# A change to a kernel

A Trainium2 kernel in raw Bass. Each change is traced through the code before it is run; then its result is given, and at the end why.

## The inputs

From the reference program:

~~~python
D_MODEL = 1024
BATCH = 1
SEQ = 256
DEPTH = 2
N_EVEN = (DEPTH + 1) // 2
N_ODD = DEPTH // 2
HEAD_DIM = 64
A_Q_HEADS = D_MODEL // 128
A_KV_HEADS = A_Q_HEADS // 4
A_GROUP = A_Q_HEADS // A_KV_HEADS
A_WIDTH = A_Q_HEADS * HEAD_DIM
KV_WIDTH = A_KV_HEADS * HEAD_DIM
WINDOW = 128
BLOCK = 128
ROPE_THETA = 10000.0
NEG_INF = -1e30
B_GROUPS = D_MODEL // 128
B_GROUP_DIM = 64
B_WIDTH = B_GROUPS * B_GROUP_DIM
CHUNK = 128
IN_WIDTH = A_WIDTH + 2 * KV_WIDTH + 2 * B_WIDTH
MIX_WIDTH = A_WIDTH + B_WIDTH
S5_GROUP = 16
S5_GROUPS = D_MODEL // S5_GROUP
S5_STATE = 64
D_FF = ((8 * D_MODEL // 3 + 127) // 128) * 128
N_EXPERTS = 8
TOP_K = 2
ALPHA = (2.0 * DEPTH) ** 0.25
BETA = (8.0 * DEPTH) ** -0.25
LN_EPS = 1e-5
kernel_name = 'hybrid_window_gqa_gmlp_s5_moe_encoder'
~~~

The reference program's inputs, by name, type and shape:

~~~text
x: float32 [1, 256, 1024]
ln_g: float32 [2, 2, 1024]
ln_b: float32 [2, 2, 1024]
mix_w_in: float32 [1, 1024, 1792]
attn_sink: float32 [1, 8]
sgu_w: float32 [1, 8, 128, 128]
sgu_b: float32 [1, 8, 128]
sgu_ln_g: float32 [1, 8, 64]
sgu_ln_b: float32 [1, 8, 64]
mix_w_out: float32 [1, 1024, 1024]
ffn_w_gate: float32 [1, 1024, 2816]
ffn_w_up: float32 [1, 1024, 2816]
ffn_w_down: float32 [1, 2816, 1024]
s5_lam_re: float32 [1, 2, 64, 64]
s5_lam_im: float32 [1, 2, 64, 64]
s5_log_dt: float32 [1, 2, 64]
s5_b_re: float32 [1, 2, 64, 64, 16]
s5_b_im: float32 [1, 2, 64, 64, 16]
s5_c_re: float32 [1, 2, 64, 16, 64]
s5_c_im: float32 [1, 2, 64, 16, 64]
s5_d: float32 [1, 64, 16]
glu_w_val: float32 [1, 1024, 1024]
glu_w_gate: float32 [1, 1024, 1024]
router_w: float32 [1, 1024, 8]
moe_w_gate: float32 [1, 8, 1024, 2816]
moe_w_up: float32 [1, 8, 1024, 2816]
moe_w_down: float32 [1, 8, 2816, 1024]
~~~

## The kernel

This version passes the check below. Parts that the changes do not touch are left out, as marked.

~~~python
import math
from contextlib import ExitStack
import numpy as np
import concourse.bass as bass
from concourse import mybir
P = 128
D = 1024
KT = D // P
SEQ = 256
MT = SEQ // P
HQ, HKV, HD = 8, 2, 64
QK = (HQ + HKV) * HD
# ... lines 13 to 15 left out
IN_W = Z0 + 512
PROJ_N = IN_W // 4
G = 8
FF = 2816
FC = 256
# ... lines 21 to 34 stand in the diff
L, NC, CG, PS = 8, 32, 16, 64
PR = 4
NT = KT * PR * 2
# ... lines 38 to 43 stand in the diff
AX = mybir.AxisListType
DEBUG = ()
class Steps:
    def __init__(self, eng, sem):
        self.eng, self.sem, self.n, self.offset = eng, sem, 0, 0
# ... lines 49 to 54 left out
        self.offset = i * per_turn
# ... lines 56 to 58 left out
        self.offset = 0
def build(nc, a, out):
    with ExitStack() as ctx:
        def sem(name):
# ... lines 63 to 69 stand in the diff
        lnp = sbuf("lnp", [2, D])
# ... lines 71 to 90 stand in the diff
                self.at = 0
            def __call__(self, *shape):
# ... lines 93 to 135 left out
        xl = res[:].rearrange("z a (j f) -> z a j f", j=L)
# ... lines 137 to 139 left out
        S = r(2, NC + 1, 2, KT * PR)
        Sz = r(2, 2, KT * PR, 2, NC)
        prod = sg[:].rearrange("z a b -> z (a b)")
# ... lines 143 to 148 left out
        names = """const_in x_in win_in wout_in lamdt_in s5_in eye_in
            act_step dve_step pool_step
            s5_ready s5_free bz_ready w1t_ps w1_sb kgen_ps kext_sb s5_bz s5_w1t s5_w2 s5_kx w1_out kx_out
# ... lines 152 to 175 stand in the diff
            sp.dma_start(lamdt, a["s5_lamdt"]).then_inc(s["lamdt_in"], 16)
            sp.dma_start(ident[:], a["ident"]).then_inc(s["eye_in"], 16)
            for dst, n in ((Bp, "s5_b"), (Cp, "s5_c")):
                sp.dma_start(dst.rearrange("z a b c d e -> z (a b c d e)"), a[n]).then_inc(s["s5_in"], 16)
# ... lines 180 to 188 stand in the diff
                           (cs.rearrange("z a b c -> z (a b c)"), "cossin"),
                           (sink, "sink"), (sgln.rearrange("z a b -> z (a b)"), "sgln")):
# ... lines 191 to 224 stand in the diff
        def s5_loads(pool):
            pool.wait_ge(s["x2_out"], 16)
            xk = x2_d.rearrange("(n j) (k f) -> k n j f", j=L, f=P)
            for k in range(KT):
                pool.dma_start(xl[NC * (k % 4):NC * (k % 4 + 1), k // 4], xk[k]).then_inc(s[f"xk_in{k // 4}"], 16)
            for k in range(2 * KT):
# ... lines 231 to 234 left out
                src = w1_d[k] if k < KT else w2_d[k - KT]
# ... lines 236 to 242 left out
        def _(pool):
# ... lines 244 to 256 left out
            for n in range(4):
                if n:
                    pool.wait_ge(s["ln_out"], 2 * n)
                if n == 2:
                    pool.dma_start(x2_d.rearrange("(m p) d -> p m d", p=P), x_tok[:]).then_inc(s["x2_out"], 16)
                for j, what in enumerate(("ln_g", "ln_b")):
# ... lines 263 to 327 stand in the diff
                pe.wait_ge(s["yt_sb"], k - 1)
            for i in range(L):
                mm = pe.transpose(ps[:, k % 2, i * NC:(i + 1) * NC], yk[0:NC, k % 2, i, :], ident[0:NC, 0:NC])
# ... lines 331 to 337 stand in the diff
                if not first:
                    pe.wait_ge(s["s5_kx"], k)
                for d in range(2):
                    for p in range(PR):
                        for ri in range(2):
                            mm = pe.matmul(ps[32 * p:32 * p + 32, 4 + d, 0:P],
# ... lines 344 to 350 left out
                for t in range(16):
                    mm = pe.transpose(ps[:, t // 4, (t % 4) * P:(t % 4 + 1) * P],
                                      w1t[:, t // 8, t % 8].rearrange("z a b -> z (a b)"), ident[:])
                    if t % 4 == 3:
                        mm.then_inc(s["w1t_ps"], 1)
# ... lines 356 to 358 left out
            def turn_x(ready, count):
                for t in range(4):
                    m, half = t // 2, t % 2
# ... lines 362 to 367 stand in the diff
                    mm.then_inc(s["xT_ps"], 1)
                pe_turns[0] += 1
            pe_turns = [0]
            turn_x("x_in", 0)
            pe.wait_ge(s["xT_sb"], 4)
            pe.wait_ge(s["win_in"], 16)
            pe.wait_ge(s["w1_sb"], 4 * KT)
            pe.wait_ge(s["s5_kx"], KT)
            for m in range(MT):
                for n in range(4):
                    for k in range(KT):
                        mm = pe.matmul(bank(4 * m + n, PROJ_N), xT[:, k, m * P:(m + 1) * P],
# ... lines 380 to 420 left out
            for hd in range(HQ):
                pe.wait_ge(s["pT_sb"], hd + 1)
                o = HD * (hd % 2)
                for kt in range(2):
                    v = hsb[:, kt, V0 + (hd // 4) * HD:V0 + (hd // 4 + 1) * HD]
                    mm = pe.matmul(ps[o:o + HD, 6 + hd // 4, (hd // 2 % 2) * SEQ:(hd // 2 % 2 + 1) * SEQ],
                                   v, pT[:, hd, kt, :], start=kt == 0, stop=kt == 1)
            mm.then_inc(s["pv_ps"], 1)
            pe.wait_ge(s["wout_in"], 16)
            pe.wait_ge(s["attn_ok"], 4)
            for m in range(MT):
                for n in range(2):
                    for k in range(KT):
                        mm = pe.matmul(bank(2 * m + n), mixT[:, k, m * P:(m + 1) * P],
# ... lines 435 to 444 stand in the diff
                    pe.wait_ge(s["ln_out"], 4)
                if k >= 2:
                    pe.wait_ge(s["u_sb"], k - 1)
                o = NC * (k % 4)
                for g in range(8):
                    mm = pe.transpose(ps[:, 4 + k % 2, g * NC:(g + 1) * NC],
# ... lines 451 to 467 left out
            for k in range(KT):
# ... lines 469 to 475 left out
                for p in range(PR):
# ... lines 477 to 485 left out
                    for g2 in range(2):
                        mm = pe.matmul(ps[o + 32 * g2:o + 32 * g2 + 32, 4 + k % 2, col],
                                       U[:, 8 * k + 2 * p + g2, :], Tb[:, k % 2, 2 * p + g2, :],
                                       start=False, stop=True, skip_group_check=True)
                mm.then_inc(s["y_ps"], 1)
                if k >= 1:
                    turn_y(pe, k - 1)
# ... lines 493 to 506 stand in the diff
            pe.wait_ge(s["xT_sb"], 12)
            for m in range(MT):
                for k in range(KT):
# ... lines 510 to 528 stand in the diff
                     ps[:, k % 2, 0:SEQ].rearrange("z (i n) -> z i n", i=L)).then_inc(s["yt_sb"], 1)
        @block.scalar
        def _(act):
            def s5_tables_act(k, first):
                if not first:
                    act.wait_ge(s["w1_out"], 16 * k)
                for t in range(4):
                    act.wait_ge(s["w1t_ps"], 4 * k + t + 1)
                    act.copy(w1[:, 4 * t:4 * t + 4].rearrange("z a b -> z (a b)"), bank(t)).then_inc(s["w1_sb"], 1)
            s5_tables_act(0, True)
            with act.Fori(1, KT) as k:
                s5_tables_act(k, False)
            def copy_xT(turn):
# ... lines 542 to 548 stand in the diff
            for m in range(MT):
                for n in range(4):
                    act.wait_ge(s["proj_ps"], 4 * m + n + 1)
                    act.copy(hsb[:, m, n * PROJ_N:(n + 1) * PROJ_N], bank(4 * m + n, PROJ_N)).then_inc(s["proj_sb"], 1)
            act.wait_ge(s["proj_sb"], 8)
            for m in range(MT):
                act.activation(hsb[:, m, U0:IN_W], hsb[:, m, U0:IN_W], ACT.Gelu_apprx_tanh).then_inc(s["gelu_ok"], 1)
# ... lines 556 to 574 left out
            for j in range(2):
                act.copy(mixT[:, 2 * j:2 * j + 2].rearrange("z a b -> z (a b)"), bank(6 + j)).then_inc(s["attn_ok"], 1)
            def norm_sqrt(n):
                for m in range(MT):
                    act.wait_ge(s["ln_var"], 1 + 2 * n + m + 1)
# ... lines 580 to 587 stand in the diff
                act.copy(U[:, 8 * k:8 * k + 8].rearrange("z a b -> z (a b)"), ps[:, 4 + k % 2, 0:8 * NC]).then_inc(s["u_sb"], 1)
            for k in range(KT):
                act.wait_ge(s["wk_used"], k + 1)
                for d in range(2):
                    src = ps[:, 6 + k % 2, d * 256:(d + 1) * 256].rearrange("z (r p n) -> z n r p", r=2, p=PR)
                    act.copy(S[:, d, 1 - d:NC + 1 - d, :, k * PR:(k + 1) * PR], src).then_inc(s["s_sb"], 1)
            for k in range(KT):
# ... lines 595 to 599 left out
                for q in range(4):
                    src = ps[32 * q:32 * q + 32, 4 + k % 2, 0:2 * P].rearrange("z (h i c) -> z i h c", h=2, i=L)
                    dst = yk[0:NC, k % 2].rearrange("z i (h q c) -> z i h q c", h=2, q=4)[:, :, :, q, :]
# ... lines 603 to 606 left out
            for c in range(GLU_CH):
                for m in range(MT):
                    act.wait_ge(s["glu_ps"], 2 * c + m + 1)
                    if c:
                        act.wait_ge(s["glu_z"], 2 * c - 1 + m)
                    act.activation(sg[:, m, :], ps[:, m, FC:2 * FC], ACT.Sigmoid).then_inc(s["glu_sig"], 1)
            norm_sqrt(2)
# ... lines 614 to 626 stand in the diff
            step = Steps(dve, s["dve_step"])
            def tt(o, x, y, op):
                step(dve.tensor_tensor(o, x, y, op))
            def ts(o, x, s1, s2, op0, op1=None):
                step(dve.tensor_scalar(o, x, s1, s2, op0, op1) if op1 is not None
                     else dve.tensor_scalar(o, x, s1, None, op0))
            def stt(o, x, sc, y, op0, op1):
                step(dve.scalar_tensor_tensor(o, x, sc, y, op0, op1))
            MUL, ADD, SUB_ = ALU.mult, ALU.add, ALU.subtract
# ... lines 636 to 868 left out
            def norm(n, add_rest):
                for m in range(MT):
                    add_rest(m)
                    for x in range(2):
                        step(dve.bn_stats(stats[:, m, x, :], res[:, m, x * 512:(x + 1) * 512]))
                    step(dve.bn_aggr(mv[:, m, :], stats[:, m].rearrange("z a b -> z (a b)")))
                    ts(ln_s[:, m, 0:1], mv[:, m, 1:2], EPS, None, ADD)
                    dve.sem_inc(s["ln_var"], 1)
                for m in range(MT):
                    dve.wait_ge(s["ln_std"], 1 + 2 * n + m + 1)
                    refine(ln_s[:, m, 2:3], ln_s[:, m, 1:2], ln_s[:, m, 0:1], ln_s[:, m, 3:4])
                    dve.wait_ge(s["ln_p"], 32 * (n + 1))
                    ts(res[:, m], res[:, m], mv[:, m, 0:1], ln_s[:, m, 2:3], SUB_, MUL)
                    tt(res[:, m], res[:, m], lnp[:, 0], MUL)
                    step(dve.tensor_tensor(x_tok[:, m], res[:, m], lnp[:, 1], ADD))
                    dve.sem_inc(s["ln_out"], 1)
            def rest_of(sem_name, count):
                def add(m):
                    if m == 0 or sem_name == "op_ps":
                        dve.wait_ge(s[sem_name], count(m))
                    for n in range(2):
                        stt(res[:, m, n * 512:(n + 1) * 512], x_tok[:, m, n * 512:(n + 1) * 512], ALPHA,
                            bank(2 * m + n), MUL, ADD)
# ... lines 892 to 900 stand in the diff
                dve.sem_inc(s["xg_ok"], 1)
            step(dve.memset(Sz.rearrange("z a b c d e -> z (a b c d e)"), 0.0))
# ... lines 903 to 931 left out
            tpf, m1, m2 = rt[:, :, 24:32], rt[:, :, 32:40], rt[:, :, 40:48]
# ... lines 933 to 938 left out
            dve.sem_inc(s["rt_ps"], 1)
            dve.wait_ge(s["rt_ps"], 3)
            ts(rt[:, :, 2:3], rt[:, :, 1:2], 1.0, None, ADD)
# ... lines 942 to 963 stand in the diff
    c = np.ascontiguousarray
    def by_k(w):
        return c(w.reshape(-1, P, w.shape[1]).transpose(1, 0, 2).reshape(P, -1))
# ... lines 967 to 975 stand in the diff
    o["ln_g"], o["ln_b"] = c(g["ln_g"].reshape(4, D)), c(g["ln_b"].reshape(4, D))
    o["sguT"] = c(g["sgu_w"][0].transpose(2, 0, 1).reshape(P, G * P))
    o["sgub"] = c(g["sgu_b"][0].T)
    o["sgln"] = c(np.concatenate([g["sgu_ln_g"][0].reshape(1, -1), g["sgu_ln_b"][0].reshape(1, -1)], axis=1))
    o["sink"] = c(g["attn_sink"])
# ... lines 981 to 987 stand in the diff
    o["s5_c"] = c(np.stack([groups(g[n][0]).transpose(3, 5, 1, 0, 2, 4) for n in ("s5_c_re", "s5_c_im")], axis=2).reshape(P, -1))
    ldt = np.broadcast_to(g["s5_log_dt"][0][:, :, None], (2, 64, PS))
    o["s5_lamdt"] = c(np.stack([groups(v).transpose(3, 4, 1, 0, 2) for v in (g["s5_lam_re"][0], g["s5_lam_im"][0], ldt)], axis=2).reshape(P, 3, NT))
    o["s5_d"] = c(g["s5_d"][0].reshape(KT, P).T)
# ... lines 992 to 997 stand in the diff
    o["cossin"] = c(np.stack([np.cos(ang), np.sin(ang)], 1).reshape(MT, P, 2, HD // 2).transpose(1, 0, 2, 3).reshape(P, -1))
# ... lines 999 to 1011 left out
~~~

## The check

Each version is built for the chip and then run in the instruction-level simulator with its race detector on. The run must end, and the outputs must be finite and agree with the reference within bounds. A version can fail by a data race, a semaphore race, a deadlock, NaN or inf, wrong values, a read of memory that it has not written, or a refusal by the build. The simulator fills memory that was never written with NaN and refuses most reads of bytes that still belong to an earlier tile.

## Change 1, to the kernel above

~~~diff
--- before.py
+++ after.py
@@ -21,14 +21,16 @@
 SUB = FC // P
 NCH = FF // FC
 NE = 8
-MOE_CH = NCH * NE
 GLU_CH = D // FC
-R = 3
-SLOT = KT * 2 * FC + SUB * D
-GLU_BASE = NCH
-MOE_BASE = NCH + GLU_CH
-MOE_TURNS = (MOE_CH - (R + 1)) // R - 1
-assert MOE_CH == (R + 1) + R * (MOE_TURNS + 1)
+ITEM = KT // 2 * 2 * FC
+PER = 3
+ITEMS = NCH * PER
+R = 11
+GLU_ITEMS = GLU_CH * 2
+MOE_ITEM0 = ITEMS + GLU_ITEMS
+assert ITEM == SUB * D and ITEMS % R == 0
+NOV = 2 * SEQ // (P + 1)
+TURNS = 1 + NE + NOV
 ALPHA = (2.0 * 2) ** 0.25
 EPS = 1e-5
 NEG = -1e30
@@ -38,6 +40,7 @@
 MAGIC = 1.5 * 2.0**23
 F32 = mybir.dt.float32
 I32 = mybir.dt.int32
+F32R = mybir.dt.float32r
 U32 = mybir.dt.uint32
 ALU = mybir.AluOpType
 ACT = mybir.ActivationFunctionType
@@ -63,7 +66,20 @@
             return ctx.enter_context(nc.semaphore(name))
         def sbuf(name, shape, dt=F32):
             return ctx.enter_context(nc.sbuf_tensor(name, [P] + list(shape), dt))
-        ring = sbuf("ring", [R * SLOT])
+        S5_SLOT = 8
+        ARENA = 23168
+        MEM = S5_SLOT * ITEM + ARENA
+        mem = sbuf("mem", [MEM])
+        base = nc.sbuf_base - 4 * MEM
+        ring = mem[:, 0:R * ITEM].rearrange("z (s n) -> z s n", s=R)
+        arena = mem[:, S5_SLOT * ITEM:MEM]
+        def over_mem(name, at, shape):
+            assert at >= R * ITEM and at + int(np.prod(shape)) <= MEM
+            return nc.alloc_sbuf_tensor_at(name, [P] + list(shape), F32R, offset=base + 4 * at)
+        wh = over_mem("wh", R * ITEM, [PER, ITEM])
+        wl = over_mem("wl", R * ITEM + PER * ITEM, [PER, ITEM])
+        xh = over_mem("xh", R * ITEM + 2 * PER * ITEM, [MT, KT, P])
+        xl_ = over_mem("xl", R * ITEM + 2 * PER * ITEM + MT * KT * P, [MT, KT, P])
         x_tok = sbuf("x_tok", [MT, D])
         xT = sbuf("xT", [KT, SEQ])
         res = sbuf("res", [MT, D])
@@ -71,20 +87,28 @@
         ident = sbuf("ident", [P])
         sg = sbuf("sg", [MT, FC])
         h = sbuf("h", [MT, FC])
-        hT = sbuf("hT", [MT, SUB, P])
+        hTh = sbuf("hTh", [MT, SUB, P], F32R)
+        hTl = sbuf("hTl", [MT, SUB, P], F32R)
         stats = sbuf("stats", [MT, 2, 6])
         mv = sbuf("mv", [MT, 2])
         ln_s = sbuf("ln_s", [MT, 4])
         a8 = sbuf("a8", [2, 2, 2, KT * PR])
         wr_sb = sbuf("wr_sb", [KT, NE])
+        rt = sbuf("rt", [MT, 64])
+        sel = sbuf("sel", [MT, NE])
         comb = sbuf("comb", [MT, NE])
-        combx = sbuf("combx", [MT, NE, NCH])
-        rt = sbuf("rt", [MT, 64])
+        posx, selx, combx = (sbuf(n, [MT, TURNS + 1]) for n in ("posx", "selx", "combx"))
+        over = sbuf("over", [6, NE])
+        over_i = sbuf("over_i", [4], I32)
         top_i = sbuf("top_i", [MT, 8], U32)
-        iota8 = sbuf("iota8", [NE])
+        iota8, iotaP = sbuf("iota8", [NE]), sbuf("iotaP", [P])
+        tri, ones = sbuf("tri", [P]), sbuf("ones", [P])
         pw_i = sbuf("pw_i", [NT], I32)
-        ARENA = 23200
-        arena = sbuf("arena", [ARENA])
+        xTf = xT[:].rearrange("z a b -> z (a b)")
+        pg = xTf[:, 0:2 * P].rearrange("z (m n) -> z m n", m=MT)
+        pgc = xTf[:, 2 * P:4 * P].rearrange("z (m n) -> z m n", m=MT)
+        scat = xTf[:, 4 * P:6 * P]
+        ysb = xTf[:, 6 * P:6 * P + D]
         ps = ctx.enter_context(nc.psum_tensor("ps", [P, 8, 512], F32))
         class Region:
             def __init__(self):
@@ -152,24 +176,17 @@
             a_done x0T_ps x0T_sb proj_ps proj_sb rope_ok qkT_ps qkT_sb sc_ps sc_sb mx_ok exp_ok p_ok
             pT_ps pT_sb pv_ps pv_sb gelu_ok vn_ok sv_ps bo_ok bT_ps bT_sb op_ps attn_ok
             ln_in ln_var ln_std ln_out xT_ps xT_sb ln_p
-            ffn_gu ffn_silu ffn_h ffn_tr ffn_hT ffn_down
             glu_ps glu_sig glu_z
-            moe_gu moe_silu moe_h moe_tr moe_hT moe_down
+            gu_used w_hi w_lo silu_ok h_ok tr_ps hT_hi hT_lo down_ok x1_lo
+            hot_ok gath_ps xe_hi xe_lo scat_ps scat_sb ysb_ok put_ps acc_ok sel_ok rank_ps route_ok res_ok
             x2_out xg_ok xk_in0 xk_in1 uT_ps u_sb wk_in0 wk_in1 tk_in0 tk_in1 s_ps s_sb scan_ok scan_p sz_ok y_ps y_g yt_ps yt_sb
             rt_ps comb_ok fin out_sent dbg wk_used""".split()
         s = {n: sem(n) for n in names}
         slot_full = [sem(f"slot_full{i}") for i in range(R)]
-        W_used = {"ffn": s["ffn_down"], "glu": s["glu_ps"], "moe": s["moe_down"]}
         def bank(i, n=512):
             return ps[:, i, 0:n]
-        def slot_views(k):
-            base = k * SLOT
-            gu = ring[:, base:base + KT * 2 * FC].rearrange("z (k n) -> z k n", k=KT)
-            dn = ring[:, base + KT * 2 * FC:base + SLOT].rearrange("z (s n) -> z s n", s=SUB)
-            return gu, dn
-        w_in_v = ring[:, 0:KT * IN_W].rearrange("z (k n) -> z k n", k=KT)
-        w_out_v = ring[:, 0:KT * D].rearrange("z (k n) -> z k n", k=KT)
-        dbg_list = [d for d in DEBUG if d in a.get("_dbg", {})]
+        w_in_v = mem[:, 0:KT * IN_W].rearrange("z (k n) -> z k n", k=KT)
+        w_out_v = mem[:, 0:KT * D].rearrange("z (k n) -> z k n", k=KT)
         block = ctx.enter_context(nc.Block())
         @block.sync
         def _(sp):
@@ -180,9 +197,10 @@
             sp.dma_start(Dp, a["s5_d"]).then_inc(s["s5_in"], 16)
             sp.dma_start(eye16, a["eye16"]).then_inc(s["s5_in"], 16)
             sp.dma_start(x_tok[:], a["x"].rearrange("(m p) d -> p m d", p=P)).then_inc(s["x_in"], 16)
-            sp.dma_start(ring[:, 0:KT * IN_W], a["w_in"]).then_inc(s["win_in"], 16)
+            sp.dma_start(mem[:, 0:KT * IN_W], a["w_in"]).then_inc(s["win_in"], 16)
             sp.dma_start(wr_sb[:].rearrange("z k e -> z (k e)"), a["w_router"]).then_inc(s["eye_in"], 16)
-            sp.dma_start(iota8[:], a["iota8"]).then_inc(s["eye_in"], 16)
+            for dst, n in ((iota8, "iota8"), (iotaP, "iotaP"), (tri, "tri")):
+                sp.dma_start(dst[:], a[n]).then_inc(s["eye_in"], 16)
             sp.wait_ge(s["a_done"], 1)
             for dst, n in ((sguT.rearrange("z a b -> z (a b)"), "sguT"), (sgub, "sgub"),
                            (mask.rearrange("z a b -> z (a b)"), "mask"),
@@ -191,34 +209,40 @@
                 src = a[n] if a[n].shape[0] == P else a[n].to_broadcast([P, a[n].shape[1]])
                 sp.dma_start(dst, src).then_inc(s["const_in"], 16)
             sp.wait_ge(s["proj_ps"], 8)
-            sp.dma_start(ring[:, 0:KT * D], a["w_out"]).then_inc(s["wout_in"], 16)
-            def load_chunk(slot, src, size=SLOT):
-                sp.dma_start(ring[:, slot * SLOT:slot * SLOT + size], src).then_inc(slot_full[slot], 16)
-            for c in [2] + [c for c in range(NCH) if c != 2]:
-                if c in (0, 1):
+            sp.dma_start(mem[:, 0:KT * D], a["w_out"]).then_inc(s["wout_in"], 16)
+            def load_item(slot, src):
+                sp.dma_start(ring[:, slot, :], src).then_inc(slot_full[slot], 16)
+            for i in (4, 5, 6, 7, 0, 1, 2, 3, 8, 9, 10):
+                if i in (0, 8):
                     sp.wait_ge(s["op_ps"], 2)
-                if c >= R:
-                    sp.wait_ge(s["ffn_down"], c - R + 1)
-                load_chunk(c % R, a["ffn_w"][c])
-            for c in range(GLU_CH):
-                item = GLU_BASE + c
-                if c < R:
-                    sp.wait_ge(s["ffn_down"], item - R + 1)
-                else:
-                    sp.wait_ge(s["glu_ps"], 2 * (c - R + 1))
-                load_chunk(item % R, a["glu_w"][c], KT * 2 * FC)
-            for c in range(R + 1):
-                if c < R:
-                    sp.wait_ge(s["glu_ps"], 2 * (GLU_CH - R + c + 1))
-                else:
-                    sp.wait_ge(s["moe_down"], c - R + 1)
-                load_chunk((MOE_BASE + c) % R, a["moe_w"][c])
-            with sp.Fori(0, MOE_TURNS + 1) as turn:
-                c = turn * R + (R + 1)
-                for j in range(R):
-                    sp.wait_ge(s["moe_down"], c + (j - R + 1))
-                    load_chunk((MOE_BASE + R + 1 + j) % R,
-                               a["moe_w"][bass.ds(c + j, 1)].rearrange("o p n -> (o p) n"))
+                load_item(i, a["ffn_w"][i])
+            for i in range(R, ITEMS):
+                sp.wait_ge(s["w_lo"], i - R + 1)
+                load_item(i % R, a["ffn_w"][i])
+            for i in range(GLU_ITEMS):
+                sp.wait_ge(s["w_lo"], ITEMS - R + i + 1)
+                load_item((ITEMS + i) % R, a["glu_w"][i])
+            for i in range(ITEMS):
+                if i == 0:
+                    sp.wait_ge(s["yt_ps"], KT)
+                elif R - GLU_ITEMS <= i < R:
+                    sp.wait_ge(s["glu_ps"], 2 * ((i - (R - GLU_ITEMS)) // 2 + 1))
+                elif i >= R:
+                    sp.wait_ge(s["w_lo"], ITEMS + i - R + 1)
+                load_item((MOE_ITEM0 + i) % R, a["moe_w"][i])
+            def load_expert(turn, e):
+                for i in range(ITEMS):
+                    sp.wait_ge(s["w_lo"], turn * ITEMS + (i - R + 1))
+                    load_item((MOE_ITEM0 + i) % R,
+                              a["moe_w"][bass.ds(e * ITEMS + i, 1)].rearrange("o p n -> (o p) n"))
+            with sp.Fori(2, 1 + NE) as turn:
+                load_expert(turn, turn - 1)
+            sp.wait_ge(s["route_ok"], 1)
+            n_over = sp.value_load(over_i[0:1, 0:1], min_val=0, max_val=NOV)
+            with sp.Fori(0, NOV) as i:
+                with sp.If(i < n_over):
+                    e = sp.value_load(over_i[0:1, bass.ds(i + 1, 1)], min_val=0, max_val=NE - 1)
+                    load_expert(i + (1 + NE), e)
             sp.wait_ge(s["fin"], 2)
             sp.dma_start(out.rearrange("(m p) d -> p m d", p=P), x_tok[:]).then_inc(s["out_sent"], 16)
             sp.wait_ge(s["out_sent"], 16)
@@ -263,65 +287,104 @@
                     pool.dma_start(lnp[:, j, :], a[what][n:n + 1, :].to_broadcast([P, D])).then_inc(s["ln_p"], 16)
                 if n == 2:
                     s5_loads(pool)
-        def swiglu_pe(pe, key, slot, use, q, first, second, last):
-            gu, dn = slot_views(slot)
-            prev = slot_views((slot - 1) % R)[1]
-            for m in range(MT):
-                if m == 0:
-                    pe.wait_ge(slot_full[slot], use)
-                if not first:
-                    pe.wait_ge(s[key + "_h"], 2 * q - 1 + m)
-                for k in range(KT):
-                    mm = pe.matmul(bank(4 + m), xT[:, k, m * P:(m + 1) * P], gu[:, k, :],
-                                   start=k == 0, stop=k == KT - 1)
-                mm.then_inc(s[key + "_gu"], 1)
-                if not first:
-                    if m == 0:
-                        swiglu_turn(pe, key, q - 1, 1, False)
-                    else:
-                        swiglu_down(pe, key, q - 1, prev, second, False)
-            swiglu_turn(pe, key, q, 0, first)
-            if last:
-                swiglu_turn(pe, key, q, 1, first)
-                swiglu_down(pe, key, q, dn, False, True)
-        def swiglu_turn(pe, key, q, m, first):
-            pe.wait_ge(s[key + "_h"], 2 * q + m + 1)
+        def products(pe, o, lhs, rhs, start, stop):
+            (lh, ll), (rh, rl) = lhs, rhs
+            pe.matmul(o, ll, rh, start=start, stop=False)
+            pe.matmul(o, lh, rl, start=False, stop=False)
+            return pe.matmul(o, lh, rh, start=False, stop=stop)
+        def gate_up(pe, n, tiles, first):
+            for j in range(2):
+                pe.wait_ge(s["w_lo"], PER * n + (j + 1))
+                if j == 0 and not first:
+                    pe.wait_ge(s["h_ok"], n)
+                for m in tiles:
+                    for k in range(KT // 2):
+                        kk = j * KT // 2 + k
+                        w = slice(k * 2 * FC, (k + 1) * 2 * FC)
+                        mm = products(pe, bank(4 + m), (xh[:, m, kk, :], xl_[:, m, kk, :]),
+                                      (wh[:, j, w], wl[:, j, w]), kk == 0, kk == KT - 1)
+                mm.then_inc(s["gu_used"], 1)
+        def turn_h(pe, n, tiles):
+            pe.wait_ge(s["h_ok"], n + 1)
+            for m in tiles:
+                for t in range(SUB):
+                    mm = pe.transpose(ps[:, 6, (m * SUB + t) * P:(m * SUB + t + 1) * P],
+                                      h[:, m, t * P:(t + 1) * P], ident[:])
+            mm.then_inc(s["tr_ps"], 1)
+        def down(pe, n, tiles, start, stop):
+            pe.wait_ge(s["hT_lo"], n + 1)
+            pe.wait_ge(s["w_lo"], PER * n + PER)
+            for m in tiles:
+                for t in range(SUB):
+                    for b in range(2):
+                        w = slice(t * D + b * 512, t * D + (b + 1) * 512)
+                        mm = products(pe, bank(2 * m + b), (hTh[:, m, t, :], hTl[:, m, t, :]),
+                                      (wh[:, 2, w], wl[:, 2, w]), start and t == 0, stop and t == SUB - 1)
+            mm.then_inc(s["down_ok"], 1)
+        def swiglu_pe(pe, turn, tiles, first, before_down, before_last):
+            n = turn * NCH
+            gate_up(pe, n, tiles, first)
+            turn_h(pe, n, tiles)
+            gate_up(pe, n + 1, tiles, False)
+            before_down()
+            down(pe, n, tiles, True, False)
+            turn_h(pe, n + 1, tiles)
+            with pe.Fori(2, NCH) as c:
+                gate_up(pe, c + n, tiles, False)
+                down(pe, c + (n - 1), tiles, False, False)
+                turn_h(pe, c + n, tiles)
+            before_last()
+            down(pe, n + (NCH - 1), tiles, False, True)
+        def split_hi(act, n, j, slot, use, first):
+            act.wait_ge(slot_full[slot], use)
             if not first:
-                pe.wait_ge(s[key + "_hT"], 2 * q - 1 + m)
-            for t in range(SUB):
-                mm = pe.transpose(ps[:, 6 + m, t * P:(t + 1) * P], h[:, m, t * P:(t + 1) * P], ident[:])
-            mm.then_inc(s[key + "_tr"], 1)
-        def swiglu_down(pe, key, q, dn, start, stop):
-            pe.wait_ge(s[key + "_hT"], 2 * q + 2)
-            for m in range(MT):
-                for n in range(2):
-                    for t in range(SUB):
-                        mm = pe.matmul(bank(2 * m + n), hT[:, m, t, :], dn[:, t, n * 512:(n + 1) * 512],
-                                       start=start and t == 0, stop=stop and t == SUB - 1)
-            mm.then_inc(s[key + "_down"], 1)
-        def swiglu_act(act, key, q, first, last):
-            for m in range(MT):
-                act.wait_ge(s[key + "_gu"], 2 * q + m + 1)
-                if not first:
-                    act.wait_ge(s[key + "_h"], 2 * q - 1 + m)
-                act.activation(sg[:, m, :], ps[:, 4 + m, 0:FC], ACT.Silu).then_inc(s[key + "_silu"], 1)
-                if m == 0 and not first:
-                    swiglu_copy(act, key, q - 1, 1, False)
-            swiglu_copy(act, key, q, 0, first)
-            if last:
-                swiglu_copy(act, key, q, 1, False)
-        def swiglu_copy(act, key, q, m, first):
-            act.wait_ge(s[key + "_tr"], 2 * q + m + 1)
-            if not first:
-                act.wait_ge(s[key + "_down"], q)
-            act.copy(hT[:, m].rearrange("z a b -> z (a b)"), ps[:, 6 + m, 0:FC]).then_inc(s[key + "_hT"], 1)
-        def swiglu_dve(dve, key, q, first, scale):
-            for m in range(MT):
-                dve.wait_ge(s[key + "_silu"], 2 * q + m + 1)
-                if not first:
-                    dve.wait_ge(s[key + "_tr"], 2 * q - 1 + m)
-                dve.scalar_tensor_tensor(h[:, m, :], sg[:, m, :], scale(m), ps[:, 4 + m, FC:2 * FC],
-                                         ALU.mult, ALU.mult).then_inc(s[key + "_h"], 1)
+                act.wait_ge(s["gu_used" if j < 2 else "down_ok"], 2 * n + (j - 1) if j < 2 else n)
+            act.copy(wh[:, j, :], ring[:, slot, :]).then_inc(s["w_hi"], 1)
+        def swiglu_act(act, turn, tiles, first, item0, uses):
+            n = turn * NCH
+            for j in range(PER):
+                split_hi(act, n, j, (item0 + j) % R, uses(j), first)
+            for c in range(NCH):
+                for part in range(PER):
+                    i = (c + 1) * PER + part
+                    if c + 1 < NCH:
+                        split_hi(act, n + (c + 1), part, (item0 + i) % R, uses(i), False)
+                    if part == 0:
+                        act.wait_ge(s["gu_used"], 2 * (n + c) + 2)
+                        if c or not first:
+                            act.wait_ge(s["h_ok"], n + c)
+                        o = sg[:, 0:len(tiles), :]
+                        act.activation(o, ps[:, 4:4 + len(tiles), 0:FC], ACT.Silu).then_inc(s["silu_ok"], 1)
+                    elif part == 1:
+                        act.wait_ge(s["tr_ps"], n + (c + 1))
+                        act.copy(hTh[:, 0:len(tiles)].rearrange("z m t n -> z (m t n)"),
+                                 ps[:, 6, 0:len(tiles) * FC]).then_inc(s["hT_hi"], 1)
+        def split_lo(dve, n, j, slot):
+            dve.wait_ge(s["w_hi"], PER * n + (j + 1))
+            dve.tensor_tensor(wl[:, j, :], ring[:, slot, :], wh[:, j, :].bitcast(F32),
+                              ALU.subtract).then_inc(s["w_lo"], 1)
+        def swiglu_dve(dve, turn, tiles, first, item0, between=None):
+            n = turn * NCH
+            for j in range(PER):
+                split_lo(dve, n, j, (item0 + j) % R)
+            for c in range(NCH):
+                for part in range(PER):
+                    if c + 1 < NCH:
+                        split_lo(dve, n + (c + 1), part, (item0 + (c + 1) * PER + part) % R)
+                    if part == 0:
+                        dve.wait_ge(s["silu_ok"], n + (c + 1))
+                        if c or not first:
+                            dve.wait_ge(s["tr_ps"], n + c)
+                        dve.tensor_tensor(h[:, 0:len(tiles), :], sg[:, 0:len(tiles), :],
+                                          ps[:, 4:4 + len(tiles), FC:2 * FC], ALU.mult).then_inc(s["h_ok"], 1)
+                    elif part == 1:
+                        dve.wait_ge(s["hT_hi"], n + (c + 1))
+                        w = len(tiles) * FC
+                        dve.tensor_tensor(hTl[:, 0:len(tiles)].rearrange("z m t n -> z (m t n)"), ps[:, 6, 0:w],
+                                          hTh[:, 0:len(tiles)].bitcast(F32).rearrange("z m t n -> z (m t n)"),
+                                          ALU.subtract).then_inc(s["hT_lo"], 1)
+                if c == 4 and between is not None:
+                    between()
         def turn_y(pe, k):
             pe.wait_ge(s["y_g"], 4 * (k + 1))
             if k >= 2:
@@ -331,7 +394,7 @@
             mm.then_inc(s["yt_ps"], 1)
         @block.tensor
         def _(pe):
-            pe.wait_ge(s["eye_in"], 48)
+            pe.wait_ge(s["eye_in"], 80)
             def s5_tables_pe(k, first):
                 pe.wait_ge(s["s5_w2"], k + 1)
                 pe.wait_ge(s["s5_bz"], k + 1)
@@ -362,6 +425,8 @@
                     pe.wait_ge(s["ln_out" if ready is None else ready], (count + m + 1) if ready is None else 16)
                     if t >= 2:
                         pe.wait_ge(s["xT_sb"], pe_turns[0] * 4 + t - 1)
+                        if pe_turns[0] == 1:
+                            pe.wait_ge(s["x1_lo"], t - 1)
                     for j in range(4):
                         mm = pe.transpose(ps[:, 6 + t % 2, j * P:(j + 1) * P],
                                           x_tok[:, m, (4 * half + j) * P:(4 * half + j + 1) * P], ident[:])
@@ -435,10 +500,8 @@
                                        w_out_v[:, k, n * 512:(n + 1) * 512], start=k == 0, stop=k == KT - 1)
                 mm.then_inc(s["op_ps"], 1)
             turn_x(None, 0)
-            pe.wait_ge(s["xT_sb"], 8)
-            for c in range(NCH):
-                swiglu_pe(pe, "ffn", c % R, 16 * (c // R + 1), c,
-                          c == 0, c == 1, c == NCH - 1)
+            pe.wait_ge(s["x1_lo"], 4)
+            swiglu_pe(pe, 0, range(MT), True, lambda: None, lambda: None)
             for k in range(KT):
                 pe.wait_ge(s["xg_ok"], k // 4 + 1)
                 if k == 0:
@@ -493,14 +556,16 @@
             turn_y(pe, KT - 1)
             pe.wait_ge(s["yt_sb"], KT)
             for c in range(GLU_CH):
-                item = GLU_BASE + c
-                pe.wait_ge(slot_full[item % R], 16 * (item // R + 1))
-                gu, _ = slot_views(item % R)
                 for m in range(MT):
                     if c:
                         pe.wait_ge(s["glu_z"], 2 * c - 1 + m)
                     for k in range(KT):
-                        mm = pe.matmul(bank(m), xT[:, k, m * P:(m + 1) * P], gu[:, k, :],
+                        item = ITEMS + 2 * c + k // (KT // 2)
+                        if m == 0 and k % (KT // 2) == 0:
+                            pe.wait_ge(slot_full[item % R], 16 * (item // R + 1))
+                        kk = k % (KT // 2)
+                        mm = pe.matmul(bank(m), xT[:, k, m * P:(m + 1) * P],
+                                       ring[:, item % R, kk * 2 * FC:(kk + 1) * 2 * FC],
                                        start=k == 0, stop=k == KT - 1)
                     mm.then_inc(s["glu_ps"], 1)
             turn_x(None, 4)
@@ -510,19 +575,45 @@
                     mm = pe.matmul(ps[:, 5, m * 8:m * 8 + 8], xT[:, k, m * P:(m + 1) * P], wr_sb[:, k, :],
                                    start=k == 0, stop=k == KT - 1)
             mm.then_inc(s["rt_ps"], 1)
-            pe.wait_ge(s["comb_ok"], 1)
-            for c in range(R + 1):
-                item = MOE_BASE + c
-                swiglu_pe(pe, "moe", item % R, 16 * (item // R + 1), c,
-                          c == 0, c == 1, False)
-            with pe.Fori(0, MOE_TURNS) as turn:
-                for j in range(R):
-                    item = MOE_BASE + R + 1 + j
-                    swiglu_pe(pe, "moe", item % R, turn * 16 + 16 * (item // R + 1), turn * R + (R + 1 + j),
-                              False, False, False)
-            for c in range(MOE_CH - R, MOE_CH):
-                item = MOE_BASE + c
-                swiglu_pe(pe, "moe", item % R, 16 * (item // R + 1), c, False, False, c == MOE_CH - 1)
+            pe.wait_ge(s["sel_ok"], 1)
+            pe.matmul(ps[:, 7, 0:NE], tri[:], sel[:, 0], start=True, stop=True)
+            pe.matmul(ps[:, 7, NE:2 * NE], tri[:], sel[:, 1], start=True, stop=False)
+            pe.matmul(ps[:, 7, NE:2 * NE], ones[:], sel[:, 0], start=False, stop=True)
+            pe.matmul(ps[:, 7, 2 * NE:3 * NE], ones[:], sel[:, 0], start=True, stop=False)
+            pe.matmul(ps[:, 7, 2 * NE:3 * NE], ones[:], sel[:, 1], start=False, stop=True).then_inc(s["rank_ps"], 1)
+            def gather(turn, first):
+                pe.wait_ge(s["hot_ok"], turn)
+                for b, k0 in ((5, 0), (7, KT // 2)):
+                    for k in range(k0, k0 + KT // 2):
+                        for m in range(MT):
+                            mm = pe.matmul(ps[:, b, (k - k0) * P:(k - k0 + 1) * P], x_tok[:, m, k * P:(k + 1) * P],
+                                           pg[:, m, :], start=m == 0, stop=m == MT - 1)
+                    mm.then_inc(s["gath_ps"], 1)
+            def expert_pe(turn):
+                pe.wait_ge(s["xe_lo"], 2 * turn)
+                def before_down():
+                    pe.wait_ge(s["acc_ok"], 2 * turn)
+                def before_last():
+                    for m in range(MT):
+                        mm = pe.transpose(ps[:, 2, m * P:(m + 1) * P], pgc[:, m, :], ident[:])
+                    mm.then_inc(s["scat_ps"], 1)
+                    gather(turn + 1, False)
+                swiglu_pe(pe, turn, [0], False, before_down, before_last)
+                pe.wait_ge(s["scat_sb"], turn)
+                pe.wait_ge(s["ysb_ok"], turn)
+                for m, b0 in ((0, 2), (1, 0)):
+                    for b in range(2):
+                        mm = pe.matmul(bank(b0 + b), scat[:, m * P:(m + 1) * P], ysb[:, b * 512:(b + 1) * 512],
+                                       start=True, stop=True)
+                    mm.then_inc(s["put_ps"], 1)
+            pe.wait_ge(s["route_ok"], 1)
+            gather(1, True)
+            with pe.Fori(1, 1 + NE) as turn:
+                expert_pe(turn)
+            n_over = pe.value_load(over_i[0:1, 0:1], min_val=0, max_val=NOV)
+            with pe.Fori(0, NOV) as i:
+                with pe.If(i < n_over):
+                    expert_pe(i + (1 + NE))
         def copy_y(act, k):
             act.wait_ge(s["yt_ps"], k + 1)
             act.copy(xT[:, k, :].rearrange("z (n i) -> z i n", i=L),
@@ -542,7 +633,8 @@
                 for t in range(4):
                     m, half = t // 2, t % 2
                     act.wait_ge(s["xT_ps"], 4 * turn + t + 1)
-                    act.copy(xT[:, 4 * half:4 * half + 4, m * P:(m + 1) * P],
+                    act.copy(xh[:, m, 4 * half:4 * half + 4, :] if turn == 1 else
+                             xT[:, 4 * half:4 * half + 4, m * P:(m + 1) * P],
                              ps[:, 6 + t % 2, :].rearrange("z (a b) -> z a b", a=4)).then_inc(s["xT_sb"], 1)
             copy_xT(0)
             act.wait_ge(s["a_done"], 1)
@@ -580,8 +672,7 @@
                     act.activation(ln_s[:, m, 1:2], ln_s[:, m, 0:1], ACT.Sqrt).then_inc(s["ln_std"], 1)
             norm_sqrt(0)
             copy_xT(1)
-            for c in range(NCH):
-                swiglu_act(act, "ffn", c, c == 0, c == NCH - 1)
+            swiglu_act(act, 0, range(MT), True, 0, lambda i: 16 * (i // R + 1))
             norm_sqrt(1)
             for k in range(KT):
                 act.wait_ge(s["uT_ps"], k + 1)
@@ -614,13 +705,27 @@
             copy_xT(2)
             act.wait_ge(s["rt_ps"], 2)
             act.activation(rt[:, :, 1:2], rt[:, :, 0:1], ACT.Exp).then_inc(s["rt_ps"], 1)
-            for c in range(R + 1):
-                swiglu_act(act, "moe", c, c == 0, False)
-            with act.Fori(0, MOE_TURNS) as turn:
-                for j in range(R):
-                    swiglu_act(act, "moe", turn * R + (R + 1 + j), False, False)
-            for c in range(MOE_CH - R, MOE_CH):
-                swiglu_act(act, "moe", c, False, c == MOE_CH - 1)
+            def xe_high(turn):
+                for x, b in enumerate((5, 7)):
+                    act.wait_ge(s["gath_ps"], 2 * turn + (x - 1))
+                    act.copy(xh[:, 0, x * KT // 2:(x + 1) * KT // 2].rearrange("z k n -> z (k n)"),
+                             bank(b)).then_inc(s["xe_hi"], 1)
+            def expert_act(turn):
+                swiglu_act(act, turn, [0], False, MOE_ITEM0,
+                           lambda i: turn * (16 * ITEMS // R) + 16 * ((MOE_ITEM0 + i) // R + 1 - ITEMS // R))
+                act.wait_ge(s["scat_ps"], turn)
+                act.copy(scat, ps[:, 2, 0:2 * P]).then_inc(s["scat_sb"], 1)
+                xe_high(turn + 1)
+                act.wait_ge(s["down_ok"], (turn + 1) * NCH)
+                act.copy(ysb.rearrange("z (b n) -> z b n", b=2), ps[:, 0:2, :]).then_inc(s["ysb_ok"], 1)
+            act.wait_ge(s["route_ok"], 1)
+            xe_high(1)
+            with act.Fori(1, 1 + NE) as turn:
+                expert_act(turn)
+            n_over = act.value_load(over_i[0:1, 0:1], min_val=0, max_val=NOV)
+            with act.Fori(0, NOV) as i:
+                with act.If(i < n_over):
+                    expert_act(i + (1 + NE))
             norm_sqrt(3)
         @block.vector
         def _(dve):
@@ -892,9 +997,15 @@
                 return add
             dve.wait_ge(s["xT_ps"], 4)
             norm(0, rest_of("op_ps", lambda m: m + 1))
-            for c in range(NCH):
-                swiglu_dve(dve, "ffn", c, c == 0, lambda m: 1.0)
-            norm(1, rest_of("ffn_down", lambda m: NCH))
+            def low_of(o, src, hi):
+                return dve.tensor_tensor(o, src, hi.bitcast(F32), SUB_)
+            for t in range(4):
+                m, half = t // 2, t % 2
+                dve.wait_ge(s["xT_sb"], 4 + t + 1)
+                low_of(xl_[:, m, 4 * half:4 * half + 4, :].rearrange("z k n -> z (k n)"), bank(6 + t % 2),
+                       xh[:, m, 4 * half:4 * half + 4, :].rearrange("z k n -> z (k n)")).then_inc(s["x1_lo"], 1)
+            swiglu_dve(dve, 0, range(MT), True, 0)
+            norm(1, rest_of("down_ok", lambda m: NCH))
             for x in range(2):
                 dve.wait_ge(s[f"xk_in{x}"], 64)
                 step(dve.tensor_copy(xg[:, x], xl[:, x].rearrange("z j (g c) -> z g j c", c=CG)))
@@ -942,22 +1053,80 @@
             step(dve.reciprocal(rt[:, :, 3:4], rt[:, :, 2:3]))
             tt(rt[:, :, 4:5], rt[:, :, 1:2], rt[:, :, 3:4], MUL)
             for m in range(MT):
-                ts(m1[:, m], iota8[:], tpf[:, m, 0:1], rt[:, m, 3:4], ALU.is_equal, MUL)
-                ts(m2[:, m], iota8[:], tpf[:, m, 1:2], rt[:, m, 4:5], ALU.is_equal, MUL)
-            tt(comb[:], m1, m2, ADD)
-            for m in range(MT):
-                step(dve.tensor_copy(combx[:, m], comb[:, m].unsqueeze(2).to_broadcast([P, NE, NCH])))
-            dve.sem_inc(s["comb_ok"], 1)
-            cx = combx[:].rearrange("z m e c -> z m (e c)")
-            for c in range(R + 1):
-                swiglu_dve(dve, "moe", c, c == 0, lambda m: cx[:, m, c:c + 1])
-            with dve.Fori(0, MOE_TURNS) as turn:
-                for j in range(R):
-                    swiglu_dve(dve, "moe", turn * R + (R + 1 + j), False,
-                               lambda m: cx[:, m, bass.ds(turn * R + (R + 1 + j), 1)])
-            for c in range(MOE_CH - R, MOE_CH):
-                swiglu_dve(dve, "moe", c, False, lambda m: cx[:, m, c:c + 1])
-            norm(3, rest_of("moe_down", lambda m: MOE_CH))
+                ts(m1[:, m], iota8[:], tpf[:, m, 0:1], None, ALU.is_equal)
+                ts(m2[:, m], iota8[:], tpf[:, m, 1:2], None, ALU.is_equal)
+                tt(sel[:, m], m1[:, m], m2[:, m], ADD)
+            step(dve.memset(ones[:], 1.0))
+            dve.sem_inc(s["sel_ok"], 1)
+            for m in range(MT):
+                ts(m1[:, m], m1[:, m], rt[:, m, 3:4], None, MUL)
+                stt(comb[:, m], m2[:, m], rt[:, m, 4:5], m1[:, m], MUL, ADD)
+            for v in (posx, selx, combx):
+                step(dve.memset(v[:], 0.0))
+            step(dve.tensor_copy(selx[:, :, 1:1 + NE], sel[:]))
+            step(dve.tensor_copy(combx[:, :, 1:1 + NE], comb[:]))
+            dve.wait_ge(s["rank_ps"], 1)
+            pos = rt[:, :, 48:56]
+            step(dve.tensor_copy(pos, ps[:, 7, 0:2 * NE].rearrange("z (m e) -> z m e", m=MT)))
+            step(dve.tensor_copy(posx[:, :, 1:1 + NE], pos))
+            cnt, rank, hot, tmp = (over[:, x, :] for x in range(4))
+            ts(cnt, ps[:, 7, 2 * NE:3 * NE], float(P), None, ALU.is_gt)
+            step(dve.memset(rank, 0.0))
+            for e in range(1, NE):
+                tt(rank[:, e:e + 1], rank[:, e - 1:e], cnt[:, e - 1:e], ADD)
+            nf = over[:, 4, :]
+            tt(nf[:, 0:1], rank[:, NE - 1:NE], cnt[:, NE - 1:NE], ADD)
+            for i in range(NOV):
+                stt(hot, rank, float(i), cnt, ALU.is_equal, MUL)
+                tt(tmp, hot, iota8[:], MUL)
+                step(dve.tensor_reduce(nf[:, 1 + i:2 + i], tmp, AX.X, ADD))
+                for dst, src in ((posx, pos), (selx, sel[:]), (combx, comb[:])):
+                    tt(m1, src, hot.unsqueeze(1).to_broadcast([P, MT, NE]), MUL)
+                    step(dve.tensor_reduce(dst[:, :, 1 + NE + i:2 + NE + i], m1, AX.X, ADD))
+            ts(posx[:, :, 1 + NE:TURNS], posx[:, :, 1 + NE:TURNS], -float(P), None, ADD)
+            step(dve.tensor_copy(over_i[:], nf[:, 0:4]))
+            def tokens_hot(turn):
+                for m in range(MT):
+                    at = bass.ds(turn, 1)
+                    ins = dve.tensor_scalar(pg[:, m, :], iotaP[:], posx[:, m, at], selx[:, m, at],
+                                            ALU.is_equal, MUL)
+                ins.then_inc(s["hot_ok"], 1)
+            def expert_dve(turn):
+                def between():
+                    at = bass.ds(turn, 1)
+                    for m in range(MT):
+                        dve.tensor_scalar(pgc[:, m, :], iotaP[:], posx[:, m, at], combx[:, m, at],
+                                          ALU.is_equal, MUL)
+                    dve.wait_ge(s["gath_ps"], 2 * turn)
+                    tokens_hot(turn + 1)
+                swiglu_dve(dve, turn, [0], False, MOE_ITEM0, between)
+                for x, b in enumerate((5, 7)):
+                    dve.wait_ge(s["xe_hi"], 2 * turn + (1 + x))
+                    low_of(xl_[:, 0, x * KT // 2:(x + 1) * KT // 2].rearrange("z k n -> z (k n)"), bank(b),
+                           xh[:, 0, x * KT // 2:(x + 1) * KT // 2].rearrange("z k n -> z (k n)")
+                           ).then_inc(s["xe_lo"], 1)
+                for m, b0 in ((0, 2), (1, 0)):
+                    dve.wait_ge(s["put_ps"], 2 * turn + (m - 1))
+                    dve.wait_ge(s["acc_ok"], 2 * turn + m)
+                    dve.tensor_tensor(res[:, m].rearrange("z (b n) -> z b n", b=2), ps[:, b0:b0 + 2, :],
+                                      res[:, m].rearrange("z (b n) -> z b n", b=2), ADD).then_inc(s["acc_ok"], 1)
+            ts(res[:, 0], x_tok[:, 0], ALPHA, None, MUL)
+            ts(res[:, 1], x_tok[:, 1], ALPHA, None, MUL)
+            dve.sem_inc(s["acc_ok"], 2)
+            tokens_hot(1)
+            dve.wait_ge(s["hot_ok"], 1)
+            dve.sem_inc(s["route_ok"], 1)
+            for x, b in enumerate((5, 7)):
+                dve.wait_ge(s["xe_hi"], 1 + x)
+                low_of(xl_[:, 0, x * KT // 2:(x + 1) * KT // 2].rearrange("z k n -> z (k n)"), bank(b),
+                       xh[:, 0, x * KT // 2:(x + 1) * KT // 2].rearrange("z k n -> z (k n)")).then_inc(s["xe_lo"], 1)
+            with dve.Fori(1, 1 + NE) as turn:
+                expert_dve(turn)
+            n_over = dve.value_load(over_i[0:1, 0:1], min_val=0, max_val=NOV)
+            with dve.Fori(0, NOV) as i:
+                with dve.If(i < n_over):
+                    expert_dve(i + (1 + NE))
+            norm(3, lambda m: None)
             dve.sem_inc(s["fin"], 2)
 def layouts(inp):
     g = {k: np.asarray(v) for k, v in inp.items()}
@@ -967,9 +1136,9 @@
     def swiglu_chunks(wg, wu, wd):
         e = wg.shape[0]
         gu = np.stack([w.reshape(e, KT, P, NCH, FC) for w in (wg, wu)], axis=4)
-        gu = gu.transpose(0, 3, 2, 1, 4, 5).reshape(e * NCH, P, KT * 2 * FC)
-        dn = wd.reshape(e, NCH, SUB, P, D).transpose(0, 1, 3, 2, 4).reshape(e * NCH, P, SUB * D)
-        return c(np.concatenate([gu, dn], axis=2))
+        gu = gu.reshape(e, 2, KT // 2, P, NCH, 2, FC).transpose(0, 4, 1, 3, 2, 5, 6).reshape(e, NCH, 2, P, ITEM)
+        dn = wd.reshape(e, NCH, 1, SUB, P, D).transpose(0, 1, 2, 4, 3, 5).reshape(e, NCH, 1, P, ITEM)
+        return c(np.concatenate([gu, dn], axis=2)).reshape(e * ITEMS, P, ITEM)
     o = {"x": c(g["x"][0])}
     o["w_in"], o["w_out"] = by_k(g["mix_w_in"][0]), by_k(g["mix_w_out"][0])
     o["w_router"] = by_k(g["router_w"][0])
@@ -981,7 +1150,8 @@
     o["ffn_w"] = swiglu_chunks(g["ffn_w_gate"], g["ffn_w_up"], g["ffn_w_down"])
     o["moe_w"] = swiglu_chunks(g["moe_w_gate"][0], g["moe_w_up"][0], g["moe_w_down"][0])
     glu = np.stack([g[n][0].reshape(KT, P, GLU_CH, FC) for n in ("glu_w_val", "glu_w_gate")], axis=3)
-    o["glu_w"] = c(glu.transpose(2, 1, 0, 3, 4).reshape(GLU_CH, P, KT * 2 * FC))
+    glu = glu.reshape(2, KT // 2, P, GLU_CH, 2, FC).transpose(3, 0, 2, 1, 4, 5)
+    o["glu_w"] = c(glu).reshape(GLU_ITEMS, P, ITEM)
     def groups(w):
         return w.reshape((2, KT, PR, 2) + w.shape[2:])
     o["s5_b"] = c(np.stack([groups(g[n][0]).transpose(3, 4, 1, 0, 2, 5) for n in ("s5_b_re", "s5_b_im")], axis=2).reshape(P, -1))
@@ -992,6 +1162,8 @@
     o["ident"] = np.eye(P, dtype=np.float32)
     o["eye16"] = c(np.tile(np.eye(CG, dtype=np.float32), (8, 1)))
     o["iota8"] = c(np.tile(np.arange(NE, dtype=np.float32), (P, 1)))
+    o["iotaP"] = c(np.tile(np.arange(P, dtype=np.float32), (P, 1)))
+    o["tri"] = np.triu(np.ones((P, P), np.float32), 1)
     pos = np.arange(SEQ, dtype=np.float32)
     inv = (10000.0 ** (-np.arange(0, HD, 2, dtype=np.float32) / HD)).astype(np.float32)
     ang = pos[:, None] * inv[None, :]
~~~

### Trace

**Step 1, the hunks in order.**
- Constants: ITEM = 4·2·256 = 2048, PER 3, ITEMS 33, R 11, GLU_ITEMS 8, MOE_ITEM0 41, NOV = 512//129 = 3, TURNS 12. F32R is added.
- Memory: `mem` holds the ring (floats 0..22528) and the arena (16384..39552); `wh`, `wl`, `xh`, `xl_` lie over it from 22528. New hTh/hTl, posx/selx/combx, over, over_i, iotaP, tri, ones; pg, pgc, scat, ysb inside xT.
- Semaphores renamed; `slot_views` and `dbg_list` removed.
- SP: item loads, an expert loop, and overflow turns under `If`.
- PE/ACT/DVE: split hi/lo SwiGLU, `turn_x` with x1_lo, GLU by items, rank matmuls, gather, scatter.
- DVE routing tables; layouts regrouped by item; iotaP and tri added.

**Step 2, space and overlays.** Old ring plus arena was 18432 + 23200 = 41632 floats; `mem` is 39552. The additions (512 more for hT, 384 for iotaP/tri/ones, a few hundred at most beyond) are less than the 2080 saved, so the total shrinks. The overlays end at 22528 + 12288 + 4096 = 38912, under 39552. Is `base` right? MEM·4 = 158208 is a multiple of 128, so padding should not shift it. Whether the left-out Region lines fit in 23168 is not shown.

**Step 3, does a load overwrite live arena?** `w_in` takes 8·1792 = 14336 floats, below 16384. After `proj_ps` 8, `w_out` fills 0..8192 and slots 4..7 cover 8192..16384: disjoint. Slots 0 and 8..10 wait `op_ps` 2, when mixT has been read. `wh` and `xh` are first written by ACT after `xT_ps` of turn 1, which follows `ln_out`, so attention is over. The S5 loads start after `x2_out`, behind `ln_out` 4, hence after the FFN. GLU items 33..40 map to slots 0..7, clear of the arena. MoE item 41 maps to slot 8 and waits `yt_ps` KT, the last read of yk. Closed.

**Step 4, slot reuse.** FFN item 11 waits w_lo 1; item 32 waits 22. GLU item i waits 23+i, the count after item 22+i. MoE i = 3..10 take slots 0..7 and wait `glu_ps` 2, 2, 4, ... in pairs, matching two items per GLU chunk. i = 11 waits w_lo 34, which is 33 plus its first item. For turn t the predecessor ends at 33 + 33(t−1) + i − 10 = 33t + i − 10, exactly the printed wait. Use counts: global item 41+33(t−1)+i gives 16·((41+i)//11+1) + 48(t−1), which equals ACT's `uses`. Each slot semaphore has one DMA in flight.

**Step 5, the SwiGLU cycle.** PE `gate_up(0)` needs w_lo 1, 2. ACT `split_hi(n+1,0)` waits gu_used 2n+1 (half 0 of chunk n), part 1 waits 2n+2, part 2 waits down_ok n+1. Could part 2 stall everything? Before it ACT has issued silu n and hT_hi n; DVE has done h and hT_lo; PE's `gate_up(n+1)` needs w_lo 3n+5, supplied by parts 0 and 1, then `down(n)` needs hT_lo n+1 and w_lo 3n+3. It proceeds. Middle chunk 5: split_hi(6,0) waits 11. Last: c = 10 issues no split, and `down` ends with down_ok 11. At turn 1, n = 11 waits gu_used 21 and down_ok 11, both already met.

**Step 6, buffers in that cycle.** sg waits h_ok n+c; h waits tr_ps n+c. hTh for n+1 waits tr_ps n+2, whose transposes follow `down(n)` on PE; the Trainium skill's TensorE page says matmuls start and complete in program order, so the old hTh/hTl were read. Bank 4/5 is overwritten only after h_ok; bank 6 only after hT_lo, awaited by the preceding `down`. ACT and DVE read bank 4 or 6 in sequence through silu_ok and hT_hi, so no bank collision.

**Step 7, turn_x.** On turn 1, t = 2 waits xT_sb 5 and x1_lo 1; DVE's low part waits xT_sb 4+t+1. Bank 6 is free of both readers. On turn 2, xT_sb counts from 8, since ACT still increments on turn 1. Closed.

**Step 8, routing values.** tri[k,m] = 1 for k<m, so the matmul counts earlier tokens; `ones` adds tile 0 for tile 1. Groups in bank 7 run one after another, so a later `start` clears only the bits of finished sums. `cnt` marks counts above 128; `rank` is an exclusive prefix; `hot` is multiplied by `cnt`, so equal ranks of normal experts vanish. Columns 9..11 hold overflow with pos − 128; column 12 stays zero for the last prefetch. At most three experts exceed 128 of 512 picks, and over_i has four words. eye_in now takes five DMAs, 80, and PE waits 80; iotaP is reached by DVE only after PE's results.

**Step 9, expert turn, counters.** hot_ok is 1 for gather(1); gath_ps is then 2. ACT xe_high(1) waits 1, 2; xe_hi 2; xe_lo 2 meets PE's wait 2·1. Between chunks, DVE writes pgc, waits gath_ps 2·turn, and rewrites pg, hot_ok turn+1. PE reads pgc with no wait of its own: is it written? PE's `turn_h(n+10)` waited h_ok n+11, a DVE instruction behind the pgc writes in a strict FIFO queue. Closed by that. gather(turn+1) writes banks 5 and 7, whose readers ended with xe_lo 2·turn.

**Step 10, scatter.** Transposes write bank 2 after `before_down` waited acc_ok 2·turn (initially 2). ACT copies scat at scat_ps turn; the put into bank 2 waits scat_sb. Banks 0, 1 are put after ysb_ok. DVE waits put_ps 2t−1 and 2t, accumulates, acc_ok 2t+2. Turn 8 leaves 18 and turn 9 needs 18. scat and ysb rewrites follow scat_ps and down_ok, behind earlier puts on PE.

**Step 11, same-engine reads.** The VectorE page warns that a DVE read after write needs a semaphore. `norm(3)` reads res with no acc_ok wait. res[:,0]: the m = 1 accumulation waited acc_ok 2t+1, so it is finished. res[:,1] comes after the stepped statistics of m = 0, which complete behind it in order; the body of `Steps` is left out, but norm's own chains depend on its waits.

**Step 12, operands and layout.** pgc and scat shapes are 128 by 128; moving widths are 512 or less. Only ACT/DVE/PE touch PSUM. `bitcast(F32)` keeps the element size. gu transposes to (e, NCH, 2, P, 4, 2, FC), which PE indexes as k·512; dn gives (P, SUB, D). Hi/lo products drop only lo·lo.

**Step 13, weighing.** No fault was found. The riskiest accesses are the overlays on the arena, closed by `sp.wait_ge(s["yt_ps"], KT)` and the `op_ps` wait, and the final res read. What remains is unseen arena fit and builder checks on F32R. The forecast is that it passes.

Verdict before the run: it passes the check (chance of passing: 75 in 100).

### Result

The version passed the check.

## Why change 1 passed

A near version failed with a data race:

~~~text
RaceCondition: Single-core race (core 0)
WRITE(mem) without proper synchronization with prior op READ(mem) which is PE instruction #1873, but this WRITE is only synchronized with PE instructions through #1872. The current op is SDMA packets on HWDGE queue of SP (qSPDynamicHW) engines 0,1,2,3,4,5,6,7,8,9,10,11,12,13,14,15 (#60 on engine 0).
Prior Instruction I-2327 :  PE Matmult wait:S[yt_sb]>=5 out=[dt.float32@ps_set:[[4096, 128], [1, 32]]] in=[dt.float32@ident_set:[[128, 32], [1, 32]], dt.float32@mem_set+16384:[[39552, 32], [1, 128]]] start_tensor_calc=True stop_tensor_calc=True is_transpose=True tile_size=(32, 128) tile_position=(0, 0) 
[cut]
~~~

From that version to this one:

~~~diff
--- before.py
+++ after.py
@@ -225,5 +225,5 @@
             for i in range(ITEMS):
                 if i == 0:
-                    sp.wait_ge(s["y_ps"], KT)
+                    sp.wait_ge(s["yt_ps"], KT)
                 elif R - GLU_ITEMS <= i < R:
                     sp.wait_ge(s["glu_ps"], 2 * ((i - (R - GLU_ITEMS)) // 2 + 1))
~~~

The riskiest place is the first MoE load. `MOE_ITEM0` is 33 + 8 = 41 and 41 % 11 = 8, so item 0 fills `ring` slot 8, floats 16384 to 18432 of `mem`. The arena begins at `S5_SLOT * ITEM` = 16384, and the message shows PE reading `mem_set+16384` in a transpose. Slot 8 may therefore be loaded only after that read.

In the PE loop, `mm.then_inc(s["y_ps"], 1)` for k = 7 comes before `turn_y(pe, k - 1)`, that is `turn_y` for 6, and before the later `turn_y(pe, KT - 1)`. So `y_ps` reaches 8 with two turns of transposes still to come. The near version waited on that count. Its message names PE #1873 with `S[yt_sb]>=5`, which fits `pe.wait_ge(s["yt_sb"], k - 1)` at k = 6, while the DMA write was ordered only through #1872, likely the matmul that raised `y_ps`.

`sp.wait_ge(s["yt_ps"], KT)` waits for the increment on the last transpose of k = 7. The TensorE page says matmuls start and complete in program order, so all earlier transposes are covered. The rule, that a DMA overwrite must wait for the last PE reader, comes from the message; the order of readers comes from the code.

On a chip. No chip run of this version is shown, and a pass in the simulator leaves that open.

The trace in hindsight. The forecast was right. Step 3 decided it: item 41 in slot 8, held by `yt_ps` KT as the last read of `yk`; step 13 named that line. Step 12 is false in "pgc and scat shapes are 128 by 128": `scat` is `xTf[:, 4 * P:6 * P]`, 128 by 256, and `pgc` holds two 128 by 128 tiles; the matmuls and transposes use 128-column slices, so nothing follows from it. Steps 2 and 3 rest on left-out Region and arena lines, step 11 on the left-out body of `Steps`. The pass settles, for the simulator, the arena fit, the F32R builder doubts and the last `res` read.

To carry over. When a ring slot overlaps a buffer that a delayed pipeline stage still reads, check that the refill waits on the semaphore of that last reader and not on the producing loop's own count, which can be complete one or two stages earlier.
